# A change to a kernel

A Trainium2 kernel in Tile. Each change is traced through the code before it is run; then its result is given, and at the end why.

## The inputs

From the reference program:

~~~python
D_MODEL = 1024
BATCH = 1
SEQ = 512
DEPTH = 1
SSM_GROUP = 16
SSM_WIDTH = D_MODEL // 2
SSM_GROUPS = SSM_WIDTH // SSM_GROUP
SSM_STATE = 64
CONV_WIDTH = D_MODEL
CONV_K = 3
D_FF = 4 * D_MODEL
NORM_EPS = 1e-6
DT_MIN = 1e-3
DT_MAX = 1e-1
SPLIT_SIZES = (SSM_WIDTH, CONV_WIDTH, CONV_WIDTH, CONV_WIDTH, D_MODEL, D_MODEL)
IN_COLS = sum(SPLIT_SIZES)
SPLIT_POINTS = tuple(int(v) for v in np.cumsum(SPLIT_SIZES)[:-1])
CTX_LEN = 256
GRID_W = 64
MIX_W = D_MODEL
F_W = MIX_W // 2
F_GROUPS = 4
F_GROUP_W = F_W // F_GROUPS
DN_W = MIX_W - F_W
DN_HEADS = 4
DK = DN_W // DN_HEADS
DV = DN_W // DN_HEADS
QK_W = DN_HEADS * DK
V_W = DN_HEADS * DV
CONV_CH = 2 * QK_W + V_W
W_IN = F_W + CONV_CH + V_W + 4 * DN_HEADS
CHUNK = 64
N_GROUPS = 4
EXPERTS_PER_GROUP = 8
N_EXPERTS = N_GROUPS * EXPERTS_PER_GROUP
TOP_K = 2
D_EXPERT = D_MODEL // 2
MOE_BLOCK = 128
EPS = 1e-6
_drawn_inputs = setup_inputs
def setup_inputs(seed=0):
    out = dict(first_inputs(seed))
    for name, value in second_inputs(seed + 1).items():
        if name != "x":
            out[name + "_2"] = value
    return out
def setup_inputs(seed=0):
    import zlib
    import numpy as np
    out = dict(_drawn_inputs(seed))
    spreads = {}
    factors = {'lam_re': 64.0,
     'lam_im': 30.208,
     'log_dt': 28.752,
     'ssm_b_re': 39.779,
     'ssm_b_im': 31.544,
     'ssm_c_re': 38.712,
     'ssm_c_im': 40.552,
     'conv_b': 4.546,
     'norm_mlp_g': 2.725,
     'ctx_2': 5.347,
     'c_ctx_2': 8.0,
     'b_mod_2': 4.131,
     'norm1_g_2': 7.313,
     'onorm_g_2': 8.0,
     'norm2_g_2': 4.418,
     'b_group_2': 8.0,
     'b_router_2': 25.938,
     'final_g_2': 8.456}
    for name, (base, spread) in spreads.items():
        noise = np.random.default_rng([zlib.crc32(name.encode()), seed]).standard_normal(out[name].shape)
        drawn = base * np.exp(spread * noise) if base else spread * noise
        out[name] = __import__('jax').numpy.asarray(drawn.astype(out[name].dtype))
    for name, factor in factors.items():
        out[name] = (out[name] * factor).astype(out[name].dtype)
    return out
~~~

## The kernel

This version passes the check below. Parts that the changes do not touch are left out, as marked.

~~~python
import math
import numpy as np
from contextlib import ExitStack
import concourse.bass as bass
from concourse import mybir
F32 = mybir.dt.float32
F32R = mybir.dt.float32r
BF16 = mybir.dt.bfloat16
I32 = mybir.dt.int32
AF = mybir.ActivationFunctionType
ALU = mybir.AluOpType
PSUM = bass.MemoryType.PSUM
P = 128
D = 1024
T = 512
# ... lines 16 to 68 left out
class Kern:
# ... lines 70 to 77 left out
    def pool(self, name, bufs=1, space=None, es=None, **kw):
        es = es or self.es
        if space is None:
            return es.enter_context(self.tc.tile_pool(name=name, bufs=bufs, **kw))
        return es.enter_context(self.tc.tile_pool(name=name, bufs=bufs, space=space, **kw))
# ... lines 83 to 170 left out
    def setup(self):
# ... lines 172 to 174 left out
        self.wes = ExitStack()
        self.es.enter_context(self.wes)
# ... lines 177 to 185 left out
        tes = ExitStack()
# ... lines 187 to 357 left out
    def s5(self, sp, u, zH, zL):
# ... lines 359 to 361 left out
        def t(tag, bufs=1):
            return sp.tile(S, F32, tag=tag, bufs=bufs, name=self.nm(tag))
        st = {}
        for j in range(16):
# ... lines 366 to 378 left out
            for i in range(2):
# ... lines 380 to 382 left out
                bu.append(b)
# ... lines 384 to 419 left out
    def block1(self):
# ... lines 421 to 423 left out
        bes = ExitStack()
        self.ap_ = ap_ = self.pool("acts", es=bes)
        aes = ExitStack()
# ... lines 427 to 435 left out
        es = ExitStack()
        kp = self.pool("s5k", es=es)
        with ExitStack() as es2:
# ... lines 439 to 447 left out
        self.fillers.append(self.s5(sp, u, zH, zL))
        cH = ap_.tile(B, F32R, tag="D", name="cH")
        cL = ap_.tile(B, F32R, tag="E", name="cL")
        cw, cb = self.v["conv_w"], self.v["conv_b"]
# ... lines 452 to 455 left out
        for i in range(0, 8, 2):
# ... lines 457 to 461 left out
            def take_val(m, ps):
# ... lines 463 to 466 left out
                V.tensor_scalar(c, vp[:, 2:], cw[:, 16 + ch:17 + ch], cb[:, ch:ch + 1], op0=ALU.mult, op1=ALU.add)
# ... lines 468 to 483 left out
        def take_gc(m, ps):
            s = cv.tile([P, T], F32, tag="cg", bufs=3, name=self.nm("sg"))
# ... lines 486 to 493 left out
        def take_gb(m, ps):
            s = tp.tile([P, T], F32, tag="sg", bufs=2, name=self.nm("sg"))
# ... lines 496 to 504 left out
        def take_gs(m, ps):
            s = tp.tile([P, T], F32, tag="sg", bufs=2, name=self.nm("sg"))
# ... lines 507 to 522 left out
        def take_h(m, ps):
# ... lines 524 to 528 left out
            else:
                s = tp.tile([P, T], F32, tag="sg", bufs=2, name=self.nm("sg"))
# ... lines 531 to 534 left out
        fes = ExitStack()
# ... lines 536 to 538 left out
        self.fillers.append(self.ctx_path(xp))
        gF = self.v["norm_final_g"]
        for gi in range(4):
            fH = ap_.tile(B, F32R, tag="D", name=self.nm("fH"))
            fL = ap_.tile(B, F32R, tag="E", name=self.nm("fL"))
            def take_f(m, ps):
                r = tp.tile([P, T], F32, tag="sg", bufs=2, name=self.nm("sg"))
# ... lines 546 to 549 left out
            if gi == 0:
                ps = self.pp.tile([P, T], F32, tag="acc", bufs=3, name=self.nm("acc"))
                nc.tensor.matmul(ps, self.ones, sq, start=True, stop=True)
                w = tp.tile([P, T], F32, tag="sg", bufs=2, name=self.nm("sg"))
                V.tensor_scalar(w, ps, 1.0 / D, 1e-6, op0=ALU.mult, op1=ALU.add)
                V.reciprocal(v2, w)
            def take_o(m, ps):
                s = tp.tile([P, T], F32, tag="sg", bufs=2, name=self.nm("sg"))
                V.tensor_mul(s, ps, v2)
                V.tensor_add(hT[:, m], hT[:, m], s)
                if gi == 3:
                    for dst, sc in ((self.sqa, 1.0), (self.sqb, gF[:, m:m + 1])):
                        if m == 0:
                            A.activation(dst, hT[:, m], AF.Square, scale=sc)
                        else:
                            s = tp.tile([P, T], F32, tag="sg", bufs=2, name=self.nm("sg"))
# ... lines 566 to 604 left out
    def mod(self):
        nc, ins = self.nc, self.ins
        with ExitStack() as es:
# ... lines 608 to 661 left out
        def t_(n):
            return dp.tile(S, F32, tag=n, name=self.nm(n))
# ... lines 664 to 674 left out
    def delta(self, dp, nt, kT, k_tok, v_tok, beta, g, qT, Sb, fresh, E, oT):
# ... lines 676 to 682 left out
        def t_(tag, shape, dt=F32, bufs=1):
            return dp.tile(shape, dt, tag=tag, bufs=bufs, name=self.nm(tag))
# ... lines 685 to 743 left out
        def pairs(aT, bT, out, mask, scale):
# ... lines 745 to 756 left out
            for d in range(2):
                o = out[:, d]
                if scale is not None:
# ... lines 760 to 853 left out
        if qT is not None:
# ... lines 855 to 861 left out
        if oT is not None:
            o_tok = oT()
# ... lines 864 to 873 left out
        for r in range(nch):
# ... lines 875 to 877 left out
            for d in range(2):
                t, par = divmod(fc[d], 2)
                sl = slice(64 * par, 64 * par + 64)
                for h in range(4):
                    hv = slice(h * P, (h + 1) * P)
                    M.matmul(vn[sl, hv], U[sl, d, h * nt + t], v_tok[sl, t, h], start=(h == 0),
                             stop=(S is None and h == 3), tile_position=(64 * par, 64 * par), skip_group_check=True)
            if S is not None:
# ... lines 886 to 893 left out
            vr = vb[:, 2 + r % 2] if qT is not None else None
            V.tensor_tensor(vs.rearrange("p (h e) -> p h e", h=4), vn.rearrange("p (h e) -> p h e", h=4),
                            es.unsqueeze(2).broadcast_to([P, 4, P]), op=ALU.mult)
            if qT is not None:
                A.copy(vr, vn)
            Sn = Sb[(r + 1) % 2]
            for d in range(2):
# ... lines 901 to 907 left out
                for h in range(4):
                    hv = slice(h * P, (h + 1) * P)
                    if S is None:
# ... lines 911 to 914 left out
            if qT is not None:
# ... lines 916 to 959 left out
    def ctx_path(self, xp):
# ... lines 961 to 968 left out
        ces = ExitStack()
# ... lines 970 to 1024 left out
        with ExitStack() as des:
# ... lines 1026 to 1029 left out
    def x_path(self):
# ... lines 1031 to 1060 left out
        r1, e_ = (self.cp.tile([P, 4], F32, name=n) for n in ("r1", "s1"))
# ... lines 1062 to 1069 left out
        des = ExitStack()
# ... lines 1071 to 1096 left out
        def behind(i, end):
            last = []
            def take(m, ps):
# ... lines 1100 to 1103 left out
                last.append((m, y))
# ... lines 1105 to 1121 left out
        self.rsqrt(r1, e_, *self.small4()[1:], 1.0 / D, 1e-6)
        pb = self.pp.tile([P, T], F32, tag="q", bufs=4, name=self.nm("bc"))
        self.spread(pb, r1, nt)
# ... lines 1125 to 1129 left out
        def oT_():
            late["o"] = dp.tile([P, 4, T], F32, tag="qT", name="oT")
            Sb.append(dp.tile([P, 8, P], F32, tag="pad0", name="S1"))
            return late["o"]
        gen = self.delta(dp, nt, kT, k_tok, v_tok, beta, g, qT, Sb, False, E, oT_)
        def run(mark=None):
            for x in gen:
                if x is not None and x == mark:
# ... lines 1138 to 1237 left out
        self.ew = [self.pool("ewa", reuse_waits="tile")]
# ... lines 1239 to 1273 left out
    def route(self, lt_ps, r2):
# ... lines 1275 to 1277 left out
        self.rank = rp.tile([P, 4, 32], F32, name="rank")
        self.vals = vals = rp.tile([P, 4, 16, 6], F32R, name="vals")
# ... lines 1280 to 1283 left out
        es = ExitStack()
        self.ew.append(self.pool("ewb", reuse_waits="tile"))
# ... lines 1286 to 1306 left out
        def t_(*shape, dt=F32):
            cnt[0] += 1
            return xp.tile([P, *shape], dt, name=f"rt{cnt[0]}")
# ... lines 1310 to 1317 left out
        def first_max(a, n):
            m, q, pm, oh = t_(4), t_(4, n), t_(4), t_(4, n)
# ... lines 1320 to 1324 left out
            V.tensor_tensor(oh, q, bc(pm, n), op=ALU.is_equal)
            return m, oh
# ... lines 1327 to 1329 left out
            A.activation(e, e, AF.Exp)
            V.tensor_reduce(s, e, axis=X, op=ALU.add)
            V.reciprocal(s, s)
            V.tensor_tensor(e, e, bc(s, n), op=ALU.mult)
            return e
        def pick(e, oh, n):
            q, s = t_(4, n), t_(4)
            V.tensor_mul(q, e, oh)
            V.tensor_reduce(s, q, axis=X, op=ALU.add)
            return s
        gm, og = first_max(L[:, :, :4], 4)
        S4 = [P, 4, 4, 8]
        el = t_(4, 4, 8)
        elg = t_(4, 8)
        ogB = og.unsqueeze(3).broadcast_to(S4)
        V.tensor_tensor(el, L[:, :, 4:].rearrange("p t (g e) -> p t g e", g=4), ogB, op=ALU.mult)
        V.tensor_tensor(elg, el[:, :, 0], el[:, :, 1], op=ALU.add)
        V.tensor_tensor(elg, elg, el[:, :, 2], op=ALU.add)
        V.tensor_tensor(elg, elg, el[:, :, 3], op=ALU.add)
        m1, o1 = first_max(elg, 8)
        e2 = t_(4, 8)
        V.scalar_tensor_tensor(e2, o1, -3e38, elg, op0=ALU.mult, op1=ALU.add)
        _, o2 = first_max(e2, 8)
        oh12, mk = t_(4, 8), t_(4, 32, dt=BF16)
        def spread(a, b):
            V.tensor_tensor(a.rearrange("p t (g e) -> p t g e", g=4), ogB, b.unsqueeze(2).broadcast_to(S4), op=ALU.mult)
        V.tensor_add(oh12, o1, o2)
        spread(mk, oh12)
        V.tensor_copy(self.toks, self.c["tok"].unsqueeze(2).broadcast_to([P, 4, 2]))
        V.tensor_copy(vals[:, :, :, 0:2], self.c["tok"].unsqueeze(2).unsqueeze(3).broadcast_to([P, 4, 16, 2]))
        rk = self.pp.tile([P, T], F32, tag="q", bufs=4, name="rk")
        M.matmul(rk[:, :128], tri, mk, start=True, stop=False, skip_group_check=True)
        for n in (3, 2, 1):
            M.matmul(rk[:, 32 * (4 - n):128], one, mk[:, :n], start=False, stop=(n == 1), skip_group_check=True)
        for t in range(4):
            M.matmul(rk[0:1, 128:160], one[:, 0:1], mk[:, t], start=(t == 0), stop=(t == 3), skip_group_check=True)
        V.scalar_tensor_tensor(self.rank, rk[:, :128].rearrange("p (t e) -> p t e", e=32), 1.0, mk,
                               op0=ALU.add, op1=ALU.mult)
        V.tensor_scalar(self.rank, self.rank, -1.0, None, op0=ALU.add)
        ov, q = t_(32)[0:1], t_(1)[0:1]
        V.tensor_scalar(ov, rk[0:1, 128:160], 1.0 / 32, -2.0 + 0.5 - 1.0 / 64, op0=ALU.mult, op1=ALU.add)
        V.tensor_scalar(ov, ov, MAGIC, MAGIC, op0=ALU.add, op1=ALU.subtract)
        V.tensor_scalar(ov, ov, 0.0, None, op0=ALU.max)
        V.tensor_copy(self.extra[:, :32], ov)
        V.tensor_reduce(q, ov, axis=X, op=ALU.max)
        V.tensor_copy(self.extra[:, 32:33], q)
        o4 = ov.rearrange("p (a c b) -> p b a c", a=2, c=2)
        V.tensor_tensor(self.both.rearrange("p (b a) -> p b a", a=2), o4[:, :, :, 0], o4[:, :, :, 1], op=ALU.add)
        pgt = pick(softmax(L[:, :, :4], gm, 4), og, 4)
        pe = softmax(elg, m1, 8)
        p1, p2 = pick(pe, o1, 8), pick(pe, o2, 8)
        den = t_(4)
        V.tensor_add(den, p1, p2)
        V.reciprocal(den, den)
        V.tensor_mul(den, den, pgt)
        V.tensor_mul(p1, p1, den)
        V.tensor_mul(p2, p2, den)
        w12, wt = t_(4, 8), t_(4, 32)
        V.tensor_tensor(w12, o1, bc(p1, 8), op=ALU.mult)
        V.tensor_tensor(e2, o2, bc(p2, 8), op=ALU.mult)
        V.tensor_add(w12, w12, e2)
        spread(wt, w12)
        w4 = wt.rearrange("p t (a c b) -> p t a c b", a=2, c=2)
        v4 = vals.rearrange("p t (b a) v -> p t a b v", a=2)
        for a in range(2):
            for c in range(2):
                hi = v4[:, :, a, :, 2 + 2 * c]
                V.tensor_copy(hi, w4[:, :, a, c])
                V.tensor_sub(v4[:, :, a, :, 3 + 2 * c], w4[:, :, a, c], f(hi))
        es.close()
    def moe(self, out):
        nc, ins, tc = self.nc, self.ins, self.tc
        V, A, M = nc.vector, nc.scalar, nc.tensor
        X = mybir.AxisListType.X
        mp = self.pool("moe", reuse_waits="tile")
        pp = self.pool("mps", space=PSUM)
        acc = self.acc
        wg, wu, wd = (ins[f"w_{n}_2"][0] for n in ("gate", "up", "down"))
        iota = self.c["iota"]
        r1 = self.rp.tile([P, 4, 512], F32, tag="h3a", name="moe1")
# ... lines 1410 to 1416 stand in the diff
            return pp.tile([P, 512], F32, tag=tag, bufs=bufs, name=self.nm(tag))
        def expert(i):
            return i % 4 * 8 + i // 4
        def load(i):
            e = expert(i)
            ts = []
            for w, k0, n in ((wu, 0, 4), (wg, 0, 4), (wu, 4, 4), (wg, 4, 4), (wd, 0, 2), (wd, 2, 2)):
                c = self.chunk % NW
                self.chunk += 1
                tl = self.ew[c >= NA].tile([P, 2048], F32, tag=f"ew{c}", name=self.nm("ew"))
                if UNGATED < self.chunk <= NW:
                    A.copy(tl[0:1, 0:1], go)
                nc.sync.dma_start(tl.rearrange("p (k c) -> p k c", k=n),
                                  w[e, k0 * P:(k0 + n) * P].rearrange("(k p) c -> p k c", p=P))
                ts.append(tl.rearrange("p (k c) -> p k c", k=n))
            return ts
        def onehot(p):
            oh = t_("oh", [P, 4, P], F32R, 2, self.lp)
            V.tensor_tensor(oh.rearrange("p t (e s) -> p t e s", e=2),
                            iota[:, :64].unsqueeze(1).unsqueeze(1).broadcast_to([P, 4, 2, 64]),
                            ranks(p).unsqueeze(3).broadcast_to([P, 4, 2, 64]),
                            op=ALU.is_equal)
            return oh
        def per_slot(oh, v):
            pw = p_("cb", 3)
            for t in range(4):
                M.matmul(pw[:, :v.shape[-1]], oh[:, t], v[:, t], start=(t == 0), stop=(t == 3))
            return pw
        def gather(out_, idx):
            nc.gpsimd.indirect_dma_start(
                out=out_, out_offset=None, in_=self.xmd,
                in_offset=bass.IndirectOffsetOnAxis(ap=idx, axis=0))
        def index(pw, tag):
            idx = t_("idx" + tag, [P, 1], I32, 2, self.lp)
            V.tensor_scalar(idx, pw[:, 0:1], float(T), None, op0=ALU.add)
            return idx
        def listed(pw, n, tag):
            w = t_("wv" + tag, [P, 2, 2], F32, 4)
            V.tensor_scalar(w[:, :, 0], pw[:, 0:1].broadcast_to([P, 2]), float(T), None, op0=ALU.add)
            V.tensor_reduce(w[:, :, 1], pw[:, 2:6].rearrange("p (e v) -> p e v", e=2), axis=X, op=ALU.add)
            for b in range(0, P, 2 * n):
                V.tensor_copy(w[b + n:b + 2 * n, 0], w[b:b + n, 0])
                V.tensor_copy(w[b:b + n, 1], w[b + n:b + 2 * n, 1])
            return w
        def fetch(p, oh):
            pw = per_slot(oh, self.vals[:, :, p])
            gather(xt, index(pw, ""))
            return listed(pw, 64, "")
        def columns():
            for hf in range(2):
                ps = p_("xt", 2)
                for k in range(4):
                    kk = 4 * hf + k
                    M.transpose(ps[:, k * P:(k + 1) * P], xt[:, kk * P:(kk + 1) * P], self.ident)
                for k in range(4):
                    kk = 4 * hf + k
                    A.activation(xs[:, kk], ps[:, k * P:(k + 1) * P], AF.Identity, scale=self.G2[:, kk:kk + 1],
                                 bias=self.sh2[:, kk:kk + 1])
        def gate_up(ws, xs, s0, tag="gu", bufs=1):
            gu = p_(tag, bufs)
            for k in range(8):
                for j in range(2):
                    M.matmul(gu[64 * j:64 * j + 64], xs[:, k, s0:s0 + 64], ws[2 * (k // 4) + j][:, k % 4],
                             start=(k == 0), stop=(k == 7), tile_position=(0, 64 * j), skip_group_check=True)
            A.activation(sg, gu[64:], AF.Silu)
            V.tensor_mul(hid, gu[:64], sg)
        def hidden():
            pt = p_("tr", 1)
            for q in range(4):
                M.transpose(pt[:, q * 64:(q + 1) * 64], hid[:, q * P:(q + 1) * P], self.ident[:64, :64])
            hT = t_("hT", [P, 4, 64])
            V.tensor_copy(hT, pt[:, :256].rearrange("p (k s) -> p k s", k=4))
            return hT
        def down(ws, hT, wsl, idf, yy, tag=""):
            dn = p_("dn", 1)
            for q in range(4):
                for j in range(2):
                    M.matmul(dn[64 * j:64 * j + 64], hT[:, q], ws[4 + q // 2][:, q % 2, 512 * j:512 * j + 512],
                             start=(q == 0), stop=(q == 3), tile_position=(0, 64 * j), skip_group_check=True)
            V.scalar_tensor_tensor(y, dn, wsl, m5, op0=ALU.mult, op1=ALU.mult)
            for j in range(2):
                cs = slice(512 * j, 512 * j + 512)
# ... lines 1499 to 1505 stand in the diff
            for j in js:
                cs = slice(512 * j, 512 * j + 512)
                for t in range(4):
                    ps = p_("cb", 3)
                    for n, (oT, yy) in enumerate(es):
                        M.matmul(ps, oT[:, t * P:(t + 1) * P], yy[:, cs], start=(n == 0), stop=(n == len(es) - 1))
                    V.tensor_add(acc[:, t, cs], acc[:, t, cs], ps)
        def combine_pair(es, at, nx, js):
            with tc.If(nx > 0) as some:
                combine(es + [(at, yyb)], js)
# ... lines 1516 to 1522 stand in the diff
            S_ = [P, 4, ne, n]
            for r in range(0, P, 64):
                V.tensor_tensor(oh[:, :, r:r + 64].rearrange("p t (e s) -> p t e s", e=ne),
                                iota[:, :n].unsqueeze(1).unsqueeze(1).broadcast_to(S_),
                                rk.unsqueeze(3).broadcast_to(S_), op=ALU.is_equal)
# ... lines 1528 to 1547 stand in the diff
                             ws[2 * (k // 4) + j][:, k % 4, 256 * c:256 * c + 256],
                             start=(k == 0), stop=(k == 7), tile_position=(0, 32 * o), skip_group_check=True)
            sb, hb = (t_(n, [P, 256])[:64] for n in ("sb", "hb"))
            A.activation(sb, gu[64:, :256], AF.Silu)
            V.tensor_mul(hb, gu[:64, :256], sb)
            return hb
        def block_down(ws, w, hb, h):
            pt = p_("tr", 1)
            for c in range(2):
                M.transpose(pt[:, c * 64:c * 64 + 64], hb[:, c * P:c * P + P], self.ident[:64, :64])
            hT = t_("hTb", [P, 4, 32])
            V.tensor_copy(hT.rearrange("p (c h) s -> p h c s", h=2), pt[:, :P].rearrange("p (h c s) -> p h c s", h=2, c=2))
            dn = p_("dn", 1)
            for q in range(4):
                for o in range(4):
                    M.matmul(dn[32 * o:32 * o + 32, :256], hT[:, q], ws[4 + q // 2][:, q % 2, 256 * o:256 * o + 256],
                             start=(q == 0), stop=(q == 3), tile_position=(0, 32 * o), skip_group_check=True)
            yb, yH = t_("sb", [P, 256]), t_("hb", [P, 256], F32R)
            V.scalar_tensor_tensor(yb, dn[:, :256], w[:, 1:2], m5b, op0=ALU.mult, op1=ALU.mult)
            A.copy(yH, yb)
            for o in range(4):
                cs, a = slice(256 * o, 256 * o + 256), slice(32 * o, 32 * o + 32)
# ... lines 1570 to 1576 stand in the diff
            nx = nc.values_load(self.both[0:1, p:p + 1], min_val=0, max_val=28,
                                engines=[mybir.EngineType.Pool, mybir.EngineType.PE, mybir.EngineType.DVE])
# ... lines 1579 to 1615 stand in the diff
        mes = ExitStack()
        mes.enter_context(tc.manual_schedule(engines={mybir.EngineType.PE}))
        with tc.high_priority():
            ohs = [onehot(p) for p in range(2)]
            pw = per_slot(ohs[0], self.toks)
            gather(xt, index(pw, ""))
            go = t_("go", [1, 1])
            A.copy(go, xt[0:1, 0:1])
        wv = [listed(per_slot(ohs[0], self.vals[:, :, 0]), 64, "")]
        nc.scalar.dma_start(m5[:64], self.mod5[:, :512].to_broadcast([64, 512]))
        nc.scalar.dma_start(m5[64:], self.mod5[:, 512:].to_broadcast([64, 512]))
        m5b = t_("m5b", [P, 256])
        for o in range(4):
            nc.scalar.dma_start(m5b[32 * o:32 * o + 32], self.mod5[:, 256 * o:256 * o + 256].to_broadcast([32, 256]))
        yyb, yx = t_("yyb", [P, D], F32R), t_("rows3", [P, D], F32R, pool=self.rp)
        for j in range(2):
            V.tensor_scalar(yyb[:, 512 * j:512 * j + 512], iota, 0.0, None, op0=ALU.mult)
            nc.gpsimd.tensor_scalar(xt1[:, 512 * j:512 * j + 512], iota, 0.0, None, op0=ALU.mult)
        columns()
# ... lines 1635 to 1645 stand in the diff
                if prev:
                    combine_pair(*prev, (0,))
# ... lines 1648 to 1654 stand in the diff
                if p < 15:
                    columns()
                hT = hidden()
# ... lines 1658 to 1664 stand in the diff
                prev, pair = (pair, ob, firsts[p][2]), []
        mes.close()
        last = 1 + 2 * INLINE
        most = nc.values_load(self.extra[0:1, 32:33], min_val=0, max_val=14)
        with tc.If(most > last):
            for i in range(32):
                nx = length(i)
                with tc.If(nx > last):
                    ws = load(i)
                    rc = t_("rc", [P, 4, 1])
# ... lines 1675 to 1681 stand in the diff
        fg = xt1
        nc.scalar.dma_start(fg, ins["final_g_2"].rearrange("(a d) -> a d", a=1).to_broadcast([P, D]))
        ss, rr, rw, rq = (mp.tile([P, 4], F32, name="f" + n) for n in ("ss", "rr", "rw", "rq"))
        for t in range(4):
            A.activation(xt, acc[:, t], AF.Square, accum_out=ss[:, t:t + 1])
        self.rsqrt(rr, ss, rw, rq, 1.0 / D, 1e-6)
        for t in range(4):
            V.scalar_tensor_tensor(acc[:, t], acc[:, t], rr[:, t:t + 1], fg, op0=ALU.mult, op1=ALU.mult)
            (nc.sync, nc.scalar)[t % 2].dma_start(out[t * P:(t + 1) * P, :], acc[:, t])
    def run(self, out):
        self.ppes = ExitStack()
        self.es.enter_context(self.ppes)
        self.dr = self.pool("dram", space=bass.MemoryType.DRAM)
        self.mod5 = self.dr.tile([1, D], F32, name="mod5")
        self.setup()
        self.block1()
        self.x_path()
        self.ppes.close()
        self.moe(out)
_INS = ["x", "norm_mix_g", "w_in", "b_in", "lam_re", "lam_im", "log_dt", "ssm_b_re", "ssm_b_im", "ssm_c_re",
        "ssm_c_im", "ssm_d", "w_glu_a", "w_glu_b", "conv_w", "conv_b", "w_conv_out", "w_out", "norm_mlp_g", "w_ff1",
        "w_ff2", "norm_final_g", "c_2", "ctx_2", "c_ctx_2", "w_mod_2", "b_mod_2", "norm1_g_2", "w_in_2", "conv_w_2",
        "a_log_2", "dt_bias_2", "onorm_g_2", "w_out_2", "norm2_g_2", "w_group_2", "b_group_2", "w_router_2",
        "b_router_2", "w_gate_2", "w_up_2", "w_down_2", "final_g_2"]
_OUT = (1, T, D)
def build(tc, ins, out):
    with ExitStack() as es:
        Kern(tc, es, ins).run(out)
def kernel(**inputs):
    import concourse.bacc as bacc
    import concourse.tile as tile
    from concourse.bass_utils import run_bass_kernel_spmd
    nc = bacc.Bacc("TRN2", target_bir_lowering=False, num_devices=1)
    arrays, ins = {}, {}
    data = {n: np.ascontiguousarray(inputs[n]) for n in _INS}
    data.update(CONSTS)
    for name, a in data.items():
        arrays[f"in_{name}_dram"] = a
        ins[name] = nc.dram_tensor(f"in_{name}_dram", a.shape, mybir.dt.from_np(a.dtype), kind="ExternalInput").ap()
    out = nc.dram_tensor("out_0_dram", _OUT, F32, kind="ExternalOutput").ap()
    with tile.TileContext(nc) as tc:
        build(tc, ins, out[0])
    r = run_bass_kernel_spmd(nc, [arrays], core_ids=[0])
    return r.results[0]["out_0_dram"]
~~~

## The check

Each version is built for the chip and then run in the instruction-level simulator with its race detector on. The run must end, and the outputs must be finite and agree with the reference within bounds. A version can fail by a data race, a semaphore race, a deadlock, NaN or inf, wrong values, a read of memory that it has not written, or a refusal by the build. The simulator fills memory that was never written with NaN and refuses most reads of bytes that still belong to an earlier tile. Tile gives a tile its slot at its first write; tiles of one tag take their slots in the order in which the code first writes them, while other ready work may be reordered; a deadlock over slots is found when the kernel is built.

## Change 1, to the kernel above

~~~diff
--- before.py
+++ after.py
@@ -1410,7 +1410,7 @@
         yr = self.rp.tile([P, 2, D], F32R, tag="h3b", name="moey")
         xt, xs, xt1 = (self.rp.tile([P, D], F32, tag=f"rows{t}", name=f"moe2{t}") for t in range(3))
         xs = xs.rearrange("p (k s) -> p k s", k=8)
-        m5, y, sg, hid = r1[:, 0], r1[:, 1], r1[:64, 2], r1[:64, 3]
+        m5, y, sg, hid = r1[:, 0], r1[:, 1], r1[64:, 2], r1[:64, 2]
         def t_(tag, shape, dt=F32, bufs=1, pool=mp):
             return pool.tile(shape, dt, tag=tag, bufs=bufs, name=self.nm(tag))
         def p_(tag, bufs):
@@ -1499,7 +1499,7 @@
                 a, b = slice(64 * j, 64 * j + 64), slice(64 - 64 * j, P - 64 * j)
                 A.copy(yy[a, cs], y[a])
                 V.tensor_sub(yy[b, cs], y[a], f(yy[a, cs]))
-            oT = t_("oT" + tag, [P, T], F32R, 1 if tag else 2)
+            oT = t_("oh" + tag if tag else "oT", [P, T], F32R, 1 if tag else 2)
             V.tensor_scalar(oT, iota, idf, None, op0=ALU.is_equal)
             return oT, yy
         def combine(es, js):
@@ -1516,7 +1516,7 @@
             with some.Else():
                 combine(es, js)
         def places(rank, o, n, tag):
-            oh = t_("oTb", [P, 4, P], F32R)
+            oh = t_("oh" + tag, [P, 4, P], F32R)
             ne = rank.shape[2]
             rk = t_("rk" + tag, [P, 4, ne])
             V.tensor_scalar(rk, rank, -float(o), None, op0=ALU.add)
@@ -1528,20 +1528,18 @@
             return oh
         def ranks(p):
             return self.rank[:, :, expert(2 * p):expert(2 * p) + 9:8]
-        def prepare(r, tag):
+        xb1 = r1[:, 3].rearrange("p (k s) -> p k s", k=8)
+        def prepare(r, xb):
             ps = p_("xt", 2)
             for k in range(8):
                 M.transpose(ps[:, 64 * k:64 * k + 64], xt1[r:r + 64, k * P:k * P + P], self.ident[r:r + 64, r:r + 64])
-            xb = t_("xb" + tag, [P, 8, 64])
             S_ = [P, 8, 64]
             V.tensor_tensor(xb, ps.rearrange("p (k s) -> p k s", k=8), self.G2.unsqueeze(2).broadcast_to(S_), op=ALU.mult)
             V.tensor_tensor(xb, xb, self.sh2.unsqueeze(2).broadcast_to(S_), op=ALU.add)
             return xb
-        def block_up(ws, xb, h, mid=None):
+        def block_up(ws, xb, h):
             gu = p_("dn", 1)
             for k in range(8):
-                if mid and k == 2:
-                    mid()
                 for o in range(4):
                     j, c = divmod(o, 2)
                     M.matmul(gu[32 * o:32 * o + 32, :256], xb[:, k, 32 * h:32 * h + 32],
@@ -1570,7 +1568,7 @@
                 A.copy(yyb[32 * h:32 * h + 32, cs], yb[a])
                 V.tensor_sub(yyb[64 + 32 * h:96 + 32 * h, cs], yb[a], f(yH[a]))
         def more(p):
-            pw = per_slot(places(ranks(p), 64, 32, "1"), self.vals[:, :, p])
+            pw = per_slot(places(ranks(p), 64, 32, "b"), self.vals[:, :, p])
             idx, w = index(pw, "1"), listed(pw, 32, "1")
             at = t_("at", [P, 1], bufs=3)
             V.tensor_scalar(at, pw[:, 0:1], float(T), None, op0=ALU.add)
@@ -1579,37 +1577,41 @@
             with tc.If(nx > 0):
                 gather(xt1[:64], idx[:64])
             return w, at, nx
-        def further(i, rank, o):
-            pw = per_slot(places(rank, o, 64, "2"), self.vals[:, :, i // 2])
-            gather(xt1[64:], index(pw, "2")[:64])
+        def further(i, oh, nx=None):
+            pw = per_slot(oh, self.vals[:, :, i // 2])
+            idx = index(pw, "2")
             w = t_("wv2", [P, 2], bufs=2)
             V.tensor_scalar(w[:, 0:1], pw[:, 0:1], float(T), None, op0=ALU.add)
             c = 2 + 2 * (i % 2)
             V.tensor_reduce(w[:, 1:2], pw[:, c:c + 2], axis=X, op=ALU.add)
+            with ExitStack() as ies:
+                if nx is not None:
+                    ies.enter_context(tc.If(nx > 1))
+                gather(xt1[64:], idx[:64])
             return w
+        def rank1(i):
+            e = expert(i)
+            return self.rank[:, :, e:e + 1]
         def wide_up(ws):
-            gate_up(ws, prepare(64, "2"), 0, "cb", 3)
+            gate_up(ws, prepare(64, t_("xb2", [P, 8, 64])), 0, "cb", 3)
         def wide_down(ws, w):
             combine([down(ws, hidden(), w[:, 1:2], w[:, 0:1], yx, "b")], range(2))
         def length(i, **kw):
             e = expert(i)
             return nc.values_load(self.extra[0:1, e:e + 1], min_val=0, max_val=14, **kw)
-        def longer(i, ws, nx, w, xb):
-            e = expert(i)
-            rank = self.rank[:, :, e:e + 1]
+        def longer(i, ws, nx, w, xb, w2):
             with tc.If(nx > 0):
                 with tc.If(nx > 1) as more_:
-                    then = []
-                    hb = block_up(ws, xb, i % 2, lambda: then.append(further(i, rank, 96)))
+                    hb = block_up(ws, xb, i % 2)
                     wide_up(ws)
                     block_down(ws, w[:, i % 2], hb, i % 2)
-                    wide_down(ws, then[0])
+                    wide_down(ws, w2)
                     with ExitStack() as ies:
                         for b in range(1, INLINE):
                             ies.enter_context(tc.If(nx > 1 + 2 * b))
-                            then = further(i, rank, 96 + 64 * b)
+                            w2 = further(i, places(rank1(i), 96 + 64 * b, 64, "b"))
                             wide_up(ws)
-                            wide_down(ws, then)
+                            wide_down(ws, w2)
                 with more_.Else():
                     block_down(ws, w[:, i % 2], block_up(ws, xb, i % 2), i % 2)
         engs = [mybir.EngineType.PE, mybir.EngineType.DVE, mybir.EngineType.Activation, mybir.EngineType.Pool]
@@ -1635,11 +1637,13 @@
         wv.append(fetch(1, ohs[1]))
         pair, prev, firsts = [], None, [more(0)]
         nx = length(0, engines=engs)
+        oh2 = places(rank1(0), 96, 64, "2")
         for i in range(32):
             p, h = divmod(i, 2)
             if h == 0 and p + 2 < 16:
                 oh = onehot(p + 2)
             ws = load(i)
+            w2 = further(i, oh2, nx)
             gate_up(ws, xs, 64 * h)
             nx0, nx = nx, length(i + 1, engines=engs) if i < 31 else None
             if h == 0:
@@ -1648,7 +1652,7 @@
                 hT = hidden()
                 if prev:
                     combine_pair(*prev, (1,))
-                xb = prepare(0, "")
+                xb = prepare(0, xb1)
                 if p < 15:
                     firsts.append(more(p + 1))
             else:
@@ -1658,7 +1662,9 @@
                 if p < 14:
                     wv.append(fetch(p + 2, oh))
             pair.append(down(ws, hT, wv[p][:, h, 1:2], wv[p][:, h, 0:1], yr[:, h]))
-            longer(i, ws, nx0, firsts[p][0], xb)
+            if i < 31:
+                oh2 = places(rank1(i + 1), 96, 64, "2")
+            longer(i, ws, nx0, firsts[p][0], xb, w2)
             if h:
                 ob = t_("ob", [P, T], F32R)
                 V.tensor_scalar(ob, iota, firsts[p][1], None, op0=ALU.is_equal)
@@ -1675,7 +1681,7 @@
                     V.tensor_scalar(rc, self.rank[:, :, expert(i):expert(i) + 1], -32.0 * last, None, op0=ALU.add)
                     with tc.For_i(last, nx, 2):
                         V.tensor_scalar(rc, rc, -64.0, None, op0=ALU.add)
-                        w = further(i, rc, 0)
+                        w = further(i, places(rc, 0, 64, "b"))
                         wide_up(ws)
                         wide_down(ws, w)
         combine_pair(*prev, range(2))
~~~

### Trace

1. The hunks in order.
- Views of `r1`: `sg` becomes `r1[64:, 2]`, `hid` becomes `r1[:64, 2]`.
- `down`: the wide `oT` takes tag "ohb" instead of "oTb" (pool `mp`, one buffer).
- `places`: tag "oh" + tag instead of "oTb".
- `prepare` takes its destination as an argument. `xb1` is `r1[:, 3]` seen as [P, 8, 64]. `block_up` loses `mid`.
- `more`: `places` with tag "b", so "ohb" and "rkb".
- `further` takes a ready one-hot tile and an optional `nx`. Its gather goes under `tc.If(nx > 1)` when `nx` is given. `rank1` is new, and `wide_up` passes a tile "xb2".
- `longer` receives `w2`; only the inner INLINE trips still call `further`.
- Main loop: `oh2` is made before the loop and once per trip, `further(i, oh2, nx)` follows `load(i)`, and `prepare(0, xb1)` is used.
- Tail loop: `further(i, places(rc, 0, 64, "b"))`.

2. Do `sg`, `hid` and `xb1` overlap? `m5` is column 0 and `y` column 1. Column 2 holds `hid` on partitions 0-63 and `sg` on 64-127. Column 3 is `xb1` on all 128. Each column is 512 fp32, and 8 × 64 = 512. In trip 0, `gate_up` writes `hid`, `prepare(0, xb1)` then writes column 3, and `hidden()` reads `hid`. With the old `hid` in column 3 this order would have destroyed it; the move to column 2 keeps it intact.

3. Are the new operands legal? `A.activation(sg, gu[64:], AF.Silu)` reads PSUM from partition 64 and writes SBUF from 64. `V.tensor_mul(hid, gu[:64], sg)` has one PSUM input at partition 0 and one SBUF input at 64, with output at 0. The Trainium skill's VectorE page puts both its hang condition and its back-end refusal on two SBUF inputs starting in different quadrants, and here there is only one. Its PSUM limit is one tensor input, and there is one. Both starts are quadrant starts. `hidden()` still transposes partitions 0-63 with `ident[:64, :64]`.

4. Who keeps `xb1` alive? It is written at even i and read by `block_up(ws, xb, i % 2)` at trips i and i+1. The next write comes at i+2, after both reads in code order. It is a view of a tracked tile, so the write after read is ordered like any other. The previous one-buffer "xb" tile had the same lifetime. Its type is F32 as before.

5. Can "ohb" cycle? Both uses are 512 four-byte elements per partition. At i = 0 the sequence is: `more(0)` before the loop writes `places` b, read by `per_slot`. `more(1)` writes it next, again read by `per_slot`. In `longer`, `wide_down` writes `oT`, read by `combine`. An INLINE trip writes `places` b, its `per_slot` reads it, and then `wide_down` writes `oT` b. In every pair the earlier tile's last PE read stands before the later tile's first write in the code, and PE is in code order under `manual_schedule`. In the tail `For_i`, `places` b is read before `oT` b is written. No tile is held across another's first write. The condition `"oh" + tag if tag else "oT"` groups as ("oh" + tag) if tag, so the ordinary `oT` keeps its two buffers.

6. Does "oh2" with one buffer cycle? Before the loop it is written for expert 0. Trip 0 reads it in `further(0, ...)`, and after `down` it is written for expert 1. Trip 15 reads expert 15's and then writes 16's. Trip 31 reads the last one and `if i < 31` skips a write. Read precedes rewrite every time. "oh2" in `mp` and "oh" in `lp` are different tags. "rk2" is consumed by its own `places`. "rkb" is [P, 4, 2] from `more` and [P, 4, 1] from the wide path; a tag's slot takes the largest, so it fits.

7. Is the right count used? At trip i the call `further(i, oh2, nx)` precedes `nx0, nx = nx, length(i + 1, ...)`. For i = 0, `nx` is `length(0)`; for i = 15 it is the value loaded in trip 14; for i = 31 the one from trip 30. `longer` gets `nx0`, the same value. `engs` includes Pool, which issues the gather. Gather and use are both conditioned on `nx > 1`, so `prepare(64, ...)` never reads a row whose gather was skipped.

8. Are the indices and weights the same? `places(rank1(i), 96, 64, "2")` has ne = 1. The loop over r = 0 and 64 fills both halves with `[P, 4, 1, 64]`, so all 128 columns are written before `per_slot` reads them. A slot without a match sums to 0 and gives index T, as before. `w2` comes from the same columns `2 + 2 * (i % 2)` of `vals` for pair i // 2. An expert with a short list only computes an unused `w2`.

9. Can the early gather overwrite live rows of `xt1[64:]`? Its last readers are the transposes of `prepare(64, ...)` in `longer(i-1)`, including INLINE trips, which precede `further(i)` in the code. `more(p + 1)` writes `xt1[:64]`, a disjoint half, and `prepare(0, xb1)` reads only that half. The first gather follows the Pool zeroing of all of `xt1`. The DMA sits in one If and its reader in another; does the wait survive? `more` has the same shape, a gather under `tc.If(nx > 0)` read outside it, and Tile derives the wait from the tile's access history. The gather is on the Pool queue only.

10. The two-buffer tags "wv2" and "idx2": in trip i, `w2` takes one slot and is read in `wide_down(ws, w2)`. The first INLINE trip takes the other after that read. By a third allocation, the first tile's reads are already past. "idx2" is read by its own gather, which waits on earlier transposes. INLINE's value is left out, but this order holds for any value.

11. PSUM: `further` takes a "cb" tile of three before `gate_up`. Its readers are the `index`, `tensor_scalar` and `tensor_reduce` on DVE, none of which needs a later PE instruction. `per_slot` is a complete group, t = 0 to 3, in its own tile. Removing `mid` takes this group out of the middle of the open "dn" group, in a different tile. The matmuls of `block_up` still run k = 0 to 7 with start and stop unchanged.

12. Space: the 2 KiB "xb" goes, and "oTb" becomes "ohb" plus "oh2", another 2 KiB. "rk1" and "rk2" become "rkb" and "rk2". The total stays level. No caller still passes `mid` or the old arguments of `further`, and `rank1` and `xb1` are defined before use.

13. Weighing: every tag rotation closes in code order, the moved views are disjoint, and the count matches its expert. The riskiest new access is the hoisted gather into `xt1[64:]`, closed by `ies.enter_context(tc.If(nx > 1))` matching `with tc.If(nx > 1) as more_` and by the earlier readers preceding it. What remains is the builder's treatment of the added If, and of a VectorE input pair at partitions 0 (PSUM) and 64 (SBUF). The forecast is a pass.

Verdict before the run: it passes the check (chance of passing: 83 in 100).

### Result

The version passed the check.

## Why change 1 passed

A near version deadlocked:

~~~text
DeadlockException: Deadlock detected!
Tile ew_1608_10964 (needed by I-10965, InstDMACopy from kernel.py::1429) is waiting for a slot of tag 'ew0' of pool 'ewa' (bufs=1); all of that tag's slots are held by ew_1457_10057.
Tile ew_1609_10966 (needed by I-10967, InstDMACopy from kernel.py::1429) is waiting for a slot of tag 'ew1' of pool 'ewa' (bufs=1); all of that tag's slots are held by ew_1458_10059.
Tile ew_1610_10968 (needed by I-10969, InstDMACopy from kernel.py::1429) is waiting for a slot of tag 'ew2' of pool 'ewa' (bufs=1); all of that tag's slots are held by ew_1459_10061.
[cut]
~~~

From that version to this one:

~~~diff
--- before.py
+++ after.py
@@ -1610,5 +1610,5 @@
                         for b in range(1, INLINE):
                             ies.enter_context(tc.If(nx > 1 + 2 * b))
-                            w2 = further(i, places(rank1(i), 96 + 64 * b, 64, "2"))
+                            w2 = further(i, places(rank1(i), 96 + 64 * b, 64, "b"))
                             wide_up(ws)
                             wide_down(ws, w2)
@@ -1682,5 +1682,5 @@
                     with tc.For_i(last, nx, 2):
                         V.tensor_scalar(rc, rc, -64.0, None, op0=ALU.add)
-                        w = further(i, places(rc, 0, 64, "2"))
+                        w = further(i, places(rc, 0, 64, "b"))
                         wide_up(ws)
                         wide_down(ws, w)
~~~

The riskiest place is the one-buffer tag "oh2". `oh2 = places(rank1(i + 1), 96, 64, "2")` is written before `longer(i, ...)`, and its only reader, `w2 = further(i, oh2, nx)`, comes in the next trip. That tile therefore stays live through all of `longer(i)`. Inside it, the INLINE trips call `places(rank1(i), 96 + 64 * b, 64, "b")`. Tag "b" keeps them out of the held slot. Each "ohb" tile is read by its `per_slot`, or by `combine` for the wide `oT`, before the next one is written.

The near version used "2" there. Its new "oh2" tile would need the slot held for expert i+1. Release needs the matmuls of the next trip's `further`, which stand later in PE's manual order, behind work that needs the new tile. That is a cycle found at build. The printed message names only ew0 to ew2 tiles of pool `ewa`, and the rest is cut. Those loads are likely later victims, since the weights in use cannot be released. The tail's `places(rc, 0, 64, "b")` is likely not needed against this cycle, because the last "oh2" has been read in trip 31; that edit alone was not run. The rule, one slot per buffer and first writes in code order, comes from the stated build behaviour; the message shows its form.

On a chip. No chip run of this version is shown, and a pass in the simulator leaves that open.

The trace in hindsight. The forecast was right. Steps 5 and 6 decide it: "ohb" and "oh2" are separate tags, and each one's read precedes its rewrite. Step 6 does not say that expert i+1's tile is held across `longer(i)`, the reason the tags must differ, and step 13 ranks the gather instead.

Step 2 is false: "`prepare(0, xb1)` then writes column 3, and `hidden()` reads `hid`". In the even branch `hT = hidden()` stands before `xb = prepare(0, xb1)`. A `hid` in column 3 would instead have overwritten `xb1` in the odd trip's `gate_up`, before `block_up` reads it.

The pass settles step 13's doubts about the added If and the partition 0/64 inputs for the checker only. Step 10 allows for the unprinted INLINE.

To carry over. When a one-buffer tile is prepared a trip ahead, list every allocation of its tag between its first write and its last read, nested conditional trips included; where the manual order puts that last read behind work that needs the new tile, any one there needs another tag or buffer, or the prepared tile has to be written after it.
